# A change to a kernel

A Trainium2 kernel in raw Bass for eight cores. Each change is traced through the code before it is run; then its result is given, and at the end why.

## The inputs

From the reference program:

~~~python
D_MODEL = 2048
BATCH = 1
SEQ = 8192
DEPTH = 1
DEC_BATCH = 32
DEC_SEQ = 4
PAST_LEN = 16384
D_MIX = D_MODEL
D_ATTN = D_MIX // 2
D_CHUNK = D_MIX - D_ATTN
HEAD_DIM = 64
N_HEADS_A = D_ATTN // HEAD_DIM
CHUNK = 128
GROUP_WIDTH_B = 128
N_GROUPS_B = D_CHUNK // GROUP_WIDTH_B
DILATIONS = ((128, 1), (512, 4), (2048, 16))
MAX_WINDOW = 2048
BLOCK = 128
ROPE_THETA = 10000.0
EPS = 1e-6
NEG_INF = -1e30
SPLITS = (D_ATTN, 2 * D_ATTN, 3 * D_ATTN, 4 * D_ATTN, 4 * D_ATTN + D_CHUNK, 4 * D_ATTN + 2 * D_CHUNK)
D_IN = 4 * D_ATTN + 3 * D_CHUNK
def setup_inputs(seed: int = 0) -> dict:
    key = jax.random.key(seed)
    ks = jax.random.split(key, 14)
    wb = min(MAX_WINDOW, PAST_LEN)
    nrm = jax.random.normal
    f32 = jnp.float32
    return {
        'x_prompt': nrm(ks[0], (BATCH, SEQ, D_MODEL), f32),
        'x_sample': nrm(ks[1], (DEC_BATCH, DEC_SEQ, D_MODEL), f32),
        'cache_k': nrm(ks[2], (DEPTH, DEC_BATCH, wb, N_HEADS_A, HEAD_DIM), f32),
        'cache_v': nrm(ks[3], (DEPTH, DEC_BATCH, wb, N_HEADS_A, HEAD_DIM), f32),
        'norm_g': 1.0 + 0.02 * nrm(ks[4], (DEPTH, D_MODEL), f32),
        'w_in': nrm(ks[5], (DEPTH, D_MODEL, D_IN), f32) * D_MODEL ** -0.5,
        'ln_g': 1.0 + 0.02 * nrm(ks[6], (DEPTH, D_CHUNK), f32),
        'ln_b': 0.02 * nrm(ks[7], (DEPTH, D_CHUNK), f32),
        'w_s': nrm(ks[8], (DEPTH, N_GROUPS_B, CHUNK, CHUNK), f32) * CHUNK ** -0.5,
        'b_s': 1.0 + 0.02 * nrm(ks[9], (DEPTH, N_GROUPS_B, CHUNK), f32),
        'w_out': nrm(ks[10], (DEPTH, D_MIX, D_MODEL), f32) * D_MIX ** -0.5,
        'final_g': 1.0 + 0.02 * nrm(ks[11], (D_MODEL,), f32),
    }
~~~

## The kernel

This version passes the check below. Parts that the changes do not touch are left out, as marked.

~~~python
import numpy as np
from contextlib import ExitStack
import concourse.bass as bass
import concourse.mybir as mybir
from concourse.bass_utils import run_bass_kernel_spmd
F32, BF16 = mybir.dt.float32, mybir.dt.bfloat16
AF = mybir.ActivationFunctionType
ALU = mybir.AluOpType
AX = mybir.AxisListType
NCORES = 8
D = 2048
DIN = 7168
TOWN = 1024
THALO = 2048
EPS = 1e-6
SCALE = 0.125
C_Q, C_K, C_V, C_GA, C_U, C_VC, C_GB = 0, 1024, 2048, 3072, 4096, 5120, 6144
def sl(start, n, step):
    return slice(start, start + (n - 1) * step + 1, step)
class Arena:
    def __init__(self, ap, nwords):
        self.ap = ap
        self.n = nwords
        self.p = 0
    def f32(self, n):
        self.p = (self.p + 15) // 16 * 16
        a = self.ap[:, self.p:self.p + n]
        self.p += n
        assert self.p <= self.n, ("arena overflow", self.p, self.n)
        return a
    def bf(self, n):
        assert n % 2 == 0
        return self.f32(n // 2).bitcast(BF16)
def blk_rows(n):
    if n < 24:
        return 128, (n % 8) * 128
    return 16, 1024
PIECES = [C_K, C_K + 512, C_V, C_V + 512, C_VC, C_VC + 512, C_U, C_U + 512, C_Q, C_Q + 512]
SLOT = [1, 2, 0, 3, 1, 2, 0, 1, 2, 0]
SLOT_USE = [SLOT[:p].count(SLOT[p]) for p in range(10)]
PREV_PIECE = [max([q for q in range(p) if SLOT[q] == SLOT[p]], default=None) for p in range(10)]
CBLK = [24] + list(range(16, 24))
TSPLIT = ((0, 352), (352, 344), (696, 344))
def tile_list():
    def nat(n, p):
        return (p, n, blk_rows(n)[1], blk_rows(n)[0])
# ... lines 47 to 56 left out
TILES = tile_list()
NT = len(TILES)
LAST_OF_P = [max(k for k, t in enumerate(TILES) if t[0] == p) for p in range(10)]
FIRST_OF_P = [min(k for k, t in enumerate(TILES) if t[0] == p) for p in range(10)]
ROPES = [k for k, t in enumerate(TILES) if t[0] in (0, 1, 8, 9)]
ROPE_OF = {k: r for r, k in enumerate(ROPES)}
NKR = sum(1 for k in ROPES if TILES[k][0] < 2)
KVT = [k for k, t in enumerate(TILES) if t[0] < 4]
VSCR = [k for k in KVT if TILES[k][0] >= 2 and TILES[k][1] < 24]
VSCR_OF = {k: i for i, k in enumerate(VSCR)}
OWN = [k for k in KVT if TILES[k][1] >= 16]
OWN_OF = {k: i for i, k in enumerate(OWN)}
OWNK = [k for k in OWN if TILES[k][0] < 2]
OWNV = [k for k in OWN if TILES[k][0] >= 2]
LAST_READ = {n: max(k for k in KVT if TILES[k][1] == n) for n in range(25)}
LAST_ROPE_OF_BLK = {n: max(ROPE_OF[k] for k in KVT if TILES[k][1] == n and TILES[k][0] < 2) for n in range(25)}
MULS = [k for k, t in enumerate(TILES) if t[0] in (6, 7)]
MUL_OF = {k: q for q, k in enumerate(MULS)}
FIRST_MID = next(k for k, t in enumerate(TILES) if t[1] == 8)
GCOLS = [('b', 0), ('b', 1)]
# ... lines 77 to 79 left out
GTILES = [(kind, c, t0, nt) for (kind, c) in GCOLS for (t0, nt) in TSPLIT]
NG = len(GTILES)
GPIECES = [(kind, 2 * q) for q in range(4) for kind in ('b', 'a')]
GPIECE_LAST = [max(g for g, t in enumerate(GTILES) if t[0] == kind and t[1] in (c, c + 1)) for (kind, c) in GPIECES]
def order_p():
    ev = [('W', 0), ('W', 1)]
    st = dict(x=0, s=0, t=0, fr=0)
    def build(n):
        while st['x'] <= min(n + 2, 24):
            ev.append(('X', st['x']))
            st['x'] += 1
            if st['x'] <= 2:
                ev.append(('S', st['s']))
                st['s'] += 1
        while st['s'] <= min(n + 1, 24):
            ev.append(('S', st['s']))
            st['s'] += 1
        ev.append(('T', n))
        st['t'] = n + 1
    roped = []
    muls = []
    for k, (p, b, t0, nt) in enumerate(TILES):
# ... lines 102 to 112 left out
        ev.append(('N', k))
        if roped and k - roped[0] >= 2:
            ev.append(('F', ROPE_OF[roped.pop(0)]))
        ev.append(('E', k))
        if k in ROPE_OF:
            roped.append(k)
        for q in range(4, 10):
            if k == LAST_OF_P[PREV_PIECE[q]] + 1:
                ev.append(('W', q))
        if FIRST_MID <= k and (k - FIRST_MID) % 9 == 0 and (k - FIRST_MID) // 9 < 8:
            ev.append(('PC', (k - FIRST_MID) // 9))
        if k == LAST_OF_P[7] + 4:
            ev.append(('PG', 0))
        if k == LAST_OF_P[8] + 1:
            ev.append(('PG', 1))
        if k == NT - 1:
            ev.append(('PG', 2))
        if k == LAST_OF_P[3]:
            while roped:
                ev.append(('F', ROPE_OF[roped.pop(0)]))
            ev.append(('CI', 0))
        if p in (4, 5):
            pos = CBLK.index(b)
            if p == 4 and pos >= 1:
                ev.append(('R', pos - 1))
# ... lines 138 to 151 left out
        if k == FIRST_OF_P[7]:
            ev.append(('TQ', 0))
    while roped:
        ev.append(('F', ROPE_OF[roped.pop(0)]))
    return ev
ORDERP = order_p()
def order_a():
    chunks = [(g, j) for g in range(NG - 3) for j in range(16)]
    ev, gpos, late, made = [], 0, [], 0
    ns, np_, su = 0, 0, []
    for u in range(160):
        h, i = u // 20, u % 20
        if h < 7 and i == 10:
            ev.append(('QZ', h + 1))
        ev.append(('QK', u))
        if ns < 32 and u >= 4 + 4.65 * ns and ns - np_ < 2:
            ev.append(('SQ', ns))
            su.append(u)
            ns += 1
        if made < len(late) and late[made][0] <= u:
            ev.append(('GY', late[made][1]))
            made += 1
        n = len(chunks) * (u + 1) // 160
        while gpos < n:
            g, j = chunks[gpos]
            m = min(n - gpos, 16 - j)
            ev.append(('G', g, j, j + m))
            gpos += m
            if j + m == 16:
                ev.append(('GE', g))
                late.append((u + 1, g))
        if u >= 2:
            ev.append(('PV', u - 2))
        if np_ < ns and u >= su[np_] + 2 and 2 <= gpos % 16 <= 11:
            ev.append(('SP', np_, gpos // 16))
            np_ += 1
            if np_ % 2 == 0 and np_ // 2 + 1 < 16:
                ev.append(('CL', np_ // 2 + 1))
            if np_ == 32:
                ev.append(('WO', 8))
        if h >= 1 and i == 1:
            ev.append(('XC', h - 1))
        if h >= 1 and i in (2, 3, 4):
            ev.append(('FIN', h - 1, i - 2))
        if late and made and u >= late[0][0] + (3 if GTILES[late[0][1]][0] == 'a' else 0):
            ev.append(('GM', late.pop(0)[1]))
            made -= 1
        if h >= 1 and i == 4:
            ev.append(('WO', h - 1))
        if gpos >= 16 * (GPIECE_LAST[5] + 1) and ('WO', 9) not in ev:
            ev.append(('WO', 9))
    ev += [('PV', 158), ('PV', 159), ('XC', 7)]
    ev += [('GY', g) for _, g in late[made:]]
    ev += [('GM', g) for _, g in late]
    for g in range(NG - 3, NG):
        ev += [('G', g, 0, 16), ('GE', g), ('GY', g)]
        if g == NG - 3:
            ev += [('FIN', 7, part) for part in range(3)]
    ev += [('GM', g) for g in range(NG - 3, NG)]
    assert np_ == 32, np_
    order = [e[0] + str(e[1]) for e in ev if e[0] in ('GE', 'GY', 'GM')]
    assert all(order.index('GY%d' % g) < order.index('GE%d' % (g + 1)) for g in range(NG - 1))
    assert all(order.index('GM%d' % g) < order.index('GY%d' % (g + 3)) for g in range(NG - 3))
    return ev
ORDERA = order_a()
SLOTS = [(e[0], e[1]) for e in ORDERA if e[0] in ('QK', 'SQ')]
SLOT_OF = {e: n for n, e in enumerate(SLOTS)}
SP_TILE = {e[1]: e[2] for e in ORDERA if e[0] == 'SP'}
SP_BEFORE = {g: max([it for it in SP_TILE if SP_TILE[it] < g], default=None) for g in range(NG)}
def build_program():
    nc = bass.Bass("TRN2", target_bir_lowering=False)
    def din(name, shape, dt=F32):
        return nc.dram_tensor(name, list(shape), dt, kind="ExternalInput").ap()
    def dout(name, shape, dt=F32):
        return nc.dram_tensor(name, list(shape), dt, kind="ExternalOutput").ap()
# ... lines 227 to 252 left out
    kscr = nc.dram_tensor("kscr", [4, 1024, 1024], BF16, kind="Internal").ap()
    vscr = nc.dram_tensor("vscr", [3072, 8 * 192], BF16, kind="Internal").ap()
    w_in_v = w_in.rearrange("(j p) c -> p j c", p=128)
    w_out_v = w_out.rearrange("(j p) c -> p j c", p=128)
    NW = 53200
    with ExitStack() as es:
        arena_t = es.enter_context(nc.sbuf_tensor("arena", [128, NW], F32))
        ps = es.enter_context(nc.psum_tensor("ps", [128, 4096], F32))
        psb = ps[:, :].bitcast(BF16)
        def sem(name):
            return es.enter_context(nc.semaphore(name))
        def sems(name, n):
            return [sem("%s%d" % (name, i)) for i in range(n)]
        A = Arena(arena_t, NW)
# ... lines 267 to 271 left out
        KT = A.bf(8 * 3072).rearrange("p (h t) -> p h t", h=8)
# ... lines 273 to 275 left out
        QTA = A.bf(8 * 1040).rearrange("p (h t) -> p h t", h=8)
        CT = A.bf(8 * 1040).rearrange("p (h t) -> p h t", h=8)
# ... lines 278 to 288 left out
        A.p = aq_mark
# ... lines 290 to 294 left out
        A.p = aq_mark
# ... lines 296 to 299 left out
        A.p = s3_mark
# ... lines 301 to 309 left out
        A.p = s3_mark
# ... lines 311 to 316 left out
        A.p = wm_mark
# ... lines 318 to 324 left out
        os_ = [A.f32(16) for _ in range(2)]
        assert A.p <= ln_mark
        A.p = ln_mark
        Vt = A.bf(37 * 192).rearrange("p (m c) -> p m c", m=37)
        KTsP = A.bf(8 * 128).rearrange("p (h t) -> p h t", h=8)
        A.p = s3_mark
        PTf = [A.bf(512) for _ in range(3)]
        QZ = [A.bf(2 * 1024).rearrange("p (e t) -> p e t", e=2) for _ in range(2)]
        rD = A.f32(1024)
        gx = A.f32(352)
        gc = A.f32(352)
        gy = [A.bf(352) for _ in range(3)]
        assert A.p <= wm_mark
        wg_marks = [r_mark + 4096, r_mark + 6144, r_mark + 8192]
        WG = []
        for a in wg_marks:
            A.p = a
            WG.append(A.bf(16 * 256).rearrange("p (j c) -> p j c", j=16))
        KTq, Vc, WoK = [], [], []
        for a in (r_mark + 10240, r_mark + 2048):
# ... lines 345 to 349 left out
        A.p = wg_marks[2]
        WoG = [A.bf(2048), A.bf(2048)]
        A.p = r_mark
        XYc = [A.f32(1024) for _ in range(2)]
        A.p = xnT_mark
# ... lines 355 to 357 left out
        A.p = ln_mark
        fgb = A.f32(2048)
        def wo_rows(j):
            if 8 <= j < 15:
                return [KT[:, j - 8, 0:1024], KT[:, j - 8, 1024:2048]]
            if j == 15 or j < 2:
                a = {15: 0, 0: 2, 1: 4}[j]
                return [KT[:, a, 2048:3072], KT[:, a + 1, 2048:3072]]
            r = WoK[j - 2] if j < 6 else WoG[j - 6]
            return [r[:, 0:1024], r[:, 1024:2048]]
        XY = ps[:, 0:2048].rearrange("p (e t) -> p e t", e=2)
# ... lines 369 to 416 left out
        s_qzc = sem("qz_copied")
        s_g = sem("gate_full")
        s_gex = sem("gate_exp_step")
        s_gf = sem("gate_bank_free")
        s_gm = sem("gate_mul_done")
        s_wg = sems("wg_in", 3)
        s_sgs = sem("gate_samp_done")
        s_sgm = sem("gate_samp_mul_done")
        s_xc = sem("acc_x_copied")
        s_yc = sem("acc_y_copied")
        s_gx = sem("gate_copied")
        s_qk = sem("qk_done")
        s_exp = sem("exp_done")
        s_pt = sem("pt_done")
        s_pv = sem("pv_done")
        s_ln = sem("ln_done")
        s_rd = sem("rd_done")
        s_fm = sem("fin_mul_done")
        s_kc = sems("kc_in", 2)
        s_vc = sems("vc_in", 2)
# ... lines 437 to 454 left out
        def x_src(n):
            if n < 16:
                return x_halo[n * 128:(n + 1) * 128, :]
            return x_own[(n - 16) * 128:(n - 15) * 128, :] if n < 24 else x_samp[:, :]
        def own_src(b):
            return x_own[b * 128:(b + 1) * 128, :] if b < 8 else x_samp[:, :]
        def own_rows(b):
            return 128 if b < 8 else 16
        def nbank(k):
            return ps[:, (4 + k % 2) * 512:(5 + k % 2) * 512]
        def pst_of(n):
            return psb[:, (n % 2) * 2048:(n % 2 + 1) * 2048].rearrange("p (j t) -> p j t", j=16)
        def pk_of(r):
            s = r % 2
            return psb[:, (6 + s) * 1024:(6 + s) * 1024 + 512].rearrange("p (i t) -> p i t", i=4)
        def rope_bufs(r):
            s = r % 2
            return (raw[s], rt[s], rtmp[s], rob[s]) if r < NKR else (rawq[s], rtq[s], rtmpq[s], robq[s])
        def rope_tab(k):
            p, n, t0, nt = TILES[k]
            return tabs[n % 8] if p < 2 else tabq[:, n - 16, :]
        def rope_dst(k):
            p, n, t0, nt = TILES[k]
            h4 = 4 * (p % 2)
            if p >= 8:
                return QTA[:, h4:h4 + 4, t0:t0 + nt]
            if n == 24:
                return KTs[:, h4:h4 + 4, 0:16]
            lt = n * 128 if n < 16 else 2048 + t0
            return KT[:, h4:h4 + 4, lt:lt + 128]
        def mix_ps(pos):
            return ps[:, (pos % 2) * 1024:(pos % 2) * 1024 + 8 * own_rows((pos - 1) % 9)].rearrange("p (g t) -> p g t", g=8)
        def ps_slot(n):
            return ps[:, (4 + n % 2) * 512:(5 + n % 2) * 512]
        def ps_unit(u):
            return ps_slot(SLOT_OF['QK', u])
        def ps_sample(it):
            return ps_slot(SLOT_OF['SQ', it])[:, 0:72].rearrange("p (m q) -> p m q", m=9)
        def gbank(g):
            return ps[:, (6 + g % 2) * 512:(6 + g % 2) * 512 + GTILES[g][3]]
        def sample_out(it):
            c = (6 + (SP_TILE[it] + 1) % 2) * 512
            return ps[:, c:c + 8], ps[:, c + 8:c + 16]
        def gpiece(g):
            kind, c, t0, nt = GTILES[g]
            return GPIECES.index((kind, c // 2 * 2)), 128 * (c % 2)
# ... lines 501 to 527 left out
        def unit_mask(u):
            i = u % 20
            return mtab[:, 0 if i < 4 else 1 if i == 4 else 2 if i < 12 else 3 if i < 16 else 4, :]
        def tensor_program(E):
            E.wait_ge(s_const, 32)
            for ev in ORDERP:
# ... lines 534 to 544 left out
                elif ev[0] == 'N':
# ... lines 546 to 553 left out
                    W = Wst[SLOT[p]]
# ... lines 555 to 591 left out
            for ev in ORDERA:
# ... lines 593 to 605 left out
                elif ev[0] == 'PV':
# ... lines 607 to 618 left out
                    for e in range(2):
                        for n, (vt, pc, oc) in enumerate(unit_values(u, e)):
                            ins = E.matmul(out=XY[:, e, oc], lhsT=Vt[:, vt, 64 * e:64 * e + 128], rhs=PTf[u % 3][:, pc], start=(u % 20 == 0 and n < 2), stop=False, skip_group_check=True)
                    ins.then_inc(s_pv, 1)
                elif ev[0] == 'G':
                    g, j0, j1 = ev[1], ev[2], ev[3]
                    kind, c, t0, nt = GTILES[g]
                    w, cs = gpiece(g)
                    if j0 == 0:
                        E.wait_ge(s_wg[w % 3], 16 * (w // 3 + 1))
                        if g >= 2:
                            E.wait_ge(s_gx, g - 1)
                        if SP_BEFORE[g] is not None:
                            E.wait_ge(s_sos, SP_BEFORE[g] + 1)
                    for j in range(j0, j1):
                        ins = E.matmul(out=gbank(g), lhsT=WG[w % 3][:, j, cs:cs + 128], rhs=xnT[:, j, t0:t0 + nt], start=(j == 0), stop=(j == 15))
                    if j1 == 16:
                        ins.then_inc(s_g, 1)
                elif ev[0] == 'SQ':
                    it = ev[1]
                    b, hp = it // 2 % 4, it // 8 * 2 + it % 2
# ... lines 640 to 647 left out
                elif ev[0] == 'SP':
                    it, g = ev[1], ev[2]
                    hp = it // 8 * 2 + it % 2
                    qi, sub, s = it // 2, it % 2, it % 2
                    pN, pD = sample_out(it)
                    E.wait_ge(s_sm, it + 1)
                    E.wait_ge(s_vc[qi % 2], 32 * (qi // 2 + 1))
                    if it >= 1:
                        E.wait_ge(s_sos, it)
                    if g >= 1:
                        E.wait_ge(s_gx, g)
                    for m in range(8):
                        E.matmul(out=pN, lhsT=Vc[qi % 2][:, m, 128 * sub:128 * sub + 128], rhs=PTs[s][:, m, :], start=(m == 0), stop=False)
                    E.matmul(out=pN, lhsT=Vs[0:16, hp * 128:hp * 128 + 128], rhs=PTs[s][0:16, 8, :], start=False, stop=True)
                    E.wait_ge(s_ssum, it + 1)
                    E.matmul(out=pD, lhsT=onesf, rhs=PTsum[s][:, 0:8], start=True, stop=True).then_inc(s_spv, 1)
            for b in range(9):
                nt = own_rows(b)
                if b == 0:
                    E.wait_ge(s_xc, 8)
                    E.wait_ge(s_yc, 8)
                if b == 1:
                    E.wait_ge(s_exp, len(SLOTS))
                    E.wait_ge(s_gx, NG)
                    E.wait_ge(s_sos, 32)
                if b >= 2:
                    E.wait_ge(s_yf, b - 1)
                po = ps[:, (b % 2) * 2048:(b % 2 + 1) * 2048]
                parts = [(q, j) for q in range(4) for j in range(8, 16)] + [(q, j) for q in range(4) for j in range(8)]
                if b >= 1:
                    parts = [(q, j % 16) for q in range(4) for j in range(8, 24)]
                for n, (q, j) in enumerate(parts):
                    if b == 0 and q == 0:
                        if j == 8:
                            E.wait_ge(s_gm, NG)
                            E.wait_ge(s_sgm, 1)
                        if j == 0:
                            E.wait_ge(s_fm, 32)
                        E.wait_ge(s_wo[j], 32 if j in (15, 0, 1) else 16)
                    lh = QTA[:, j, b * 128:b * 128 + nt] if j < 8 else CT[:, j - 8, b * 128:b * 128 + nt]
# ... lines 688 to 690 left out
        def scalar_program(E):
            for ev in ORDERP:
                if ev[0] == 'S':
# ... lines 694 to 697 left out
                    if n >= 2:
                        E.wait_ge(s_tr, n - 1)
                    E.activation(out=xn[n % 2][0:nt, :], in_=xst[n % 2][0:nt, :], func=AF.Square, accum_out=sm[0:nt, c0:c0 + 1]).then_inc(s_ssq, 1)
                    E.wait_ge(s_ms, n + 1)
                    E.activation(out=sm[0:nt, c0 + 2:c0 + 3], in_=sm[0:nt, c0 + 1:c0 + 2], func=AF.Sqrt).then_inc(s_sd, 1)
                elif ev[0] == 'T':
                    n = ev[1]
                    nt, tok0 = blk_rows(n)
                    E.wait_ge(s_tr, n + 1)
                    if 8 <= n < 24:
                        E.wait_ge(s_nat, LAST_READ[n - 8] + 1)
                    E.activation(out=xnT[:, 0:8, tok0:tok0 + nt], in_=pst_of(n)[:, 0:8, 0:nt], func=AF.Copy).then_inc(s_xa, 1)
                elif ev[0] == 'F':
                    r = ev[1]
                    nt = TILES[ROPES[r]][3]
                    E.wait_ge(s_ktr, r + 1)
                    if r == NKR:
                        E.wait_ge(s_vcn, 8)
                        E.wait_ge(s_vcs, 16)
                    E.activation(out=rope_dst(ROPES[r]), in_=pk_of(r)[:, :, 0:nt], func=AF.Copy).then_inc(s_kt, 1)
                elif ev[0] == 'E':
                    k = ev[1]
# ... lines 720 to 722 left out
                    if k in ROPE_OF:
# ... lines 724 to 727 left out
                        if r == NKR:
                            E.wait_ge(s_mix, 9)
                        E.activation(out=rope_bufs(r)[0][0:nt, :], in_=nbank(k)[0:nt, :], func=AF.Copy).then_inc(s_natf, 1)
                    elif p < 4:
                        if k in VSCR_OF:
# ... lines 733 to 735 left out
                            if v >= 2:
                                E.wait_ge(s_vs[v % 2], 16 * (v // 2))
                            E.activation(out=vbf[v % 2][:, :, 0:3:2, :], in_=nbank(k).rearrange("p (h e c) -> p h e c", h=4, e=2), func=AF.Copy).then_inc(s_vbf, 1)
                            if n < 16:
                                E.wait_ge(s_vbf, v + 1)
                        else:
                            E.activation(out=Vs[0:16, cc:cc + 512], in_=nbank(k)[0:16, :], func=AF.Copy).then_inc(s_vsd2, 1)
                        if k in OWN_OF:
                            o = OWN_OF[k]
                            if o >= 3:
                                E.wait_ge(s_of[o % 3], 16 * (o // 3))
                            E.activation(out=of[o % 3][0:nt, :], in_=nbank(k)[0:nt, :], func=AF.Copy).then_inc(s_vf, 1)
                            E.wait_ge(s_vf, OWNV.index(k) + 1)
                        E.sem_inc(s_natf, 1)
                    elif p < 6:
# ... lines 751 to 759 left out
                    else:
# ... lines 761 to 763 left out
                        if q >= 5:
                            E.wait_ge(s_tm, q - 4)
                        E.activation(out=sil[q % 5][:, 0:nt], in_=nbank(k)[:, 0:nt], func=AF.Gelu_apprx_tanh).then_inc(s_natf, 1)
                elif ev[0] == 'R':
                    pos = ev[1]
                    nt = own_rows((pos - 1) % 9)
                    c0 = 48 + 8 * (pos % 2)
                    E.wait_ge(s_vst, 4 * pos + 4)
                    E.activation(out=sm[0:nt, c0 + 6:c0 + 7], in_=sm[0:nt, c0 + 5:c0 + 6], func=AF.Sqrt).then_inc(s_vsd, 1)
                    if pos == 1:
                        E.wait_ge(s_vsf, 1)
                        E.wait_ge(s_xfree, 1)
                        E.activation(out=vcn[0:16, 8, :], in_=vco[0][0:16, :], func=AF.Copy).then_inc(s_vns, 1)
            for ev in ORDERA:
                if ev[0] == 'QK':
# ... lines 779 to 782 left out
                    if u >= 3:
                        E.wait_ge(s_pv, u - 2)
                    E.activation(out=PTf[u % 3], in_=ps_unit(u), func=AF.Exp, scale=SCALE).then_inc(s_exp, 1)
                elif ev[0] == 'XC':
                    hp = ev[1]
                    E.wait_ge(s_pv, 20 * (hp + 1))
                    if hp >= 1:
                        E.wait_ge(s_fm, 4 * hp)
                    E.activation(out=XYc[0], in_=XY[:, 0, :], func=AF.Copy).then_inc(s_xc, 1)
                elif ev[0] == 'FIN' and ev[2] == 0:
                    hp = ev[1]
                    E.wait_ge(s_xc, hp + 1)
                    if hp >= 1:
                        E.wait_ge(s_fm, 4 * hp)
                    E.activation(out=rD[0:64, :], in_=XYc[0][64:128, :], func=AF.Ln).then_inc(s_ln, 1)
                elif ev[0] == 'FIN' and ev[2] == 1:
                    hp = ev[1]
                    E.wait_ge(s_yc, hp + 1)
                    E.activation(out=rD[64:128, :], in_=XYc[1][0:64, :], func=AF.Ln).then_inc(s_ln, 1)
                elif ev[0] == 'FIN':
                    hp = ev[1]
                    E.wait_ge(s_ln, 2 * hp + 2)
                    E.activation(out=rD, in_=rD, func=AF.Exp, scale=-1.0).then_inc(s_rd, 1)
                elif ev[0] == 'GE':
                    g = ev[1]
                    nt = GTILES[g][3]
                    x = gx[:, 0:nt]
                    E.wait_ge(s_gx, g + 1)
                    if g >= 1:
                        E.wait_ge(s_gf, g)
                    E.activation(out=x, in_=gc[:, 0:nt], func=AF.Exp, scale=-1.0).then_inc(s_gex, 1)
                    E.wait_ge(s_gex, 3 * g + 1)
                    E.activation(out=x, in_=x, func=AF.Ln, bias=1.0).then_inc(s_gex, 1)
                    E.wait_ge(s_gex, 3 * g + 2)
                    E.activation(out=x, in_=x, func=AF.Exp, scale=-1.0).then_inc(s_gex, 1)
                elif ev[0] == 'SQ':
                    it = ev[1]
                    s = it % 2
                    E.wait_ge(s_qk, SLOT_OF['SQ', it] + 1)
                    if it >= 2:
                        E.wait_ge(s_spv, it - 1)
                    E.activation(out=PTs[s], in_=ps_sample(it), func=AF.Exp, scale=SCALE).then_inc(s_exp, 1)
            for b in range(9):
                nt = own_rows(b)
                s = b % 2
                c = 20 + 4 * s
                E.wait_ge(s_yf, b + 1)
                E.activation(out=xst3[s][0:nt, :], in_=yf[s][0:nt, :], func=AF.Square, accum_out=sm[0:nt, c:c + 1]).then_inc(s_yss, 1)
                E.wait_ge(s_yms, b + 1)
                E.activation(out=sm[0:nt, c + 2:c + 3], in_=sm[0:nt, c + 1:c + 2], func=AF.Sqrt).then_inc(s_ysd, 1)
        def vector_program(E):
            E.wait_ge(s_gbc, 16)
            for ev in ORDERP:
                if ev[0] == 'S':
# ... lines 837 to 839 left out
                    E.wait_ge(s_ssq, n + 1)
                    E.tensor_scalar(out=sm[0:nt, c0 + 1:c0 + 2], in0=sm[0:nt, c0:c0 + 1], scalar1=1.0 / D, scalar2=EPS, op0=ALU.mult, op1=ALU.add).then_inc(s_ms, 1)
                    E.wait_ge(s_sd, n + 1)
                    E.reciprocal(out=sm[0:nt, c0 + 3:c0 + 4], in_=sm[0:nt, c0 + 2:c0 + 3]).then_inc(s_rstd, 1)
                    E.wait_ge(s_rstd, n + 1)
                    E.scalar_tensor_tensor(out=xn[n % 2][0:nt, :], in0=xst[n % 2][0:nt, :], scalar=sm[0:nt, c0 + 3:c0 + 4], in1=gbc[0:nt, :],
                                           op0=ALU.mult, op1=ALU.mult).then_inc(s_xn, 1)
                elif ev[0] == 'T':
                    n = ev[1]
# ... lines 849 to 853 left out
                elif ev[0] == 'E' and ev[1] in ROPE_OF:
# ... lines 855 to 861 left out
                    SN = tb[0:nt, 64:96].unsqueeze(1).to_broadcast([nt, 8, 32])
                    SP = tb[0:nt, 96:128].unsqueeze(1).to_broadcast([nt, 8, 32])
# ... lines 864 to 868 left out
                    if r >= 2:
                        E.wait_ge(s_rob, r - 1)
                        ok = [o for o in OWNK if ROPE_OF[o] <= r - 2]
                        if ok:
                            E.wait_ge(s_rof, len(ok))
                    E.tensor_tensor(out=tm4[0:nt, :, 0, :], in0=rw4[0:nt, :, 1, :], in1=SN, op=ALU.mult).then_inc(s_rtmp, 1)
                    E.tensor_tensor(out=tm4[0:nt, :, 1, :], in0=rw4[0:nt, :, 0, :], in1=SP, op=ALU.mult).then_inc(s_rtmp, 1)
                    E.wait_ge(s_rt, r + 1)
                    E.wait_ge(s_rtmp, 2 * r + 2)
# ... lines 878 to 880 left out
                elif ev[0] == 'E' and TILES[ev[1]][0] == 5:
# ... lines 882 to 888 left out
                    E.wait_ge(s_vst, 4 * pos + 1)
                    E.tensor_scalar(out=sm[0:nt, c0 + 3:c0 + 4], in0=sm[0:nt, c0 + 2:c0 + 3], scalar1=1.0 / 1024, scalar2=None, op0=ALU.mult).then_inc(s_vst, 1)
                    E.wait_ge(s_vst, 4 * pos + 2)
                    if pos == 0:
# ... lines 893 to 905 left out
                    E.wait_ge(s_vsq, pos + 1)
                    E.tensor_scalar(out=sm[0:nt, c0 + 5:c0 + 6], in0=sm[0:nt, c0 + 4:c0 + 5], scalar1=1.0 / 1024, scalar2=EPS, op0=ALU.mult, op1=ALU.add).then_inc(s_vst, 1)
                elif ev[0] == 'R':
                    pos = ev[1]
# ... lines 910 to 915 left out
                    E.scalar_tensor_tensor(out=vco[pos % 2][0:nt, :], in0=vcc[pos % 2][0:nt, :], scalar=sm[0:nt, c0 + 7:c0 + 8], in1=lng[0:nt, :],
                                           op0=ALU.mult, op1=ALU.mult).then_inc(s_vco, 1)
                elif ev[0] == 'M':
                    pos = ev[1]
# ... lines 920 to 930 left out
                elif ev[0] == 'D':
# ... lines 932 to 937 left out
                    c = CT[:, 4 * (p % 2) + cb, t0:t0 + nt]
                    E.tensor_tensor(out=c, in0=c, in1=sil[q % 5][:, 0:nt], op=ALU.mult).then_inc(s_tm, 1)
            E.memset(QsBD.rearrange("p b h q -> p (b h q)"), 0.0).then_inc(s_qs, 1)
            E.wait_ge(s_kt, len(ROPES))
            E.memset(QZ[0][64:128, 0], 0.0).then_inc(s_qz, 1)
            E.memset(QZ[0][0:64, 1], 0.0).then_inc(s_qz, 1)
            for h in range(2):
                E.tensor_copy(out=QZ[0][64 * h:64 * h + 64, h], in_=QTA[64 * h:64 * h + 64, 0, 0:1024]).then_inc(s_qzc, 1)
            E.memset(KTsP.rearrange("p h t -> p (h t)"), 0.0).then_inc(s_qs, 1)
            E.wait_ge(s_qs, 2)
            for b in range(4):
                E.tensor_copy(out=QsBD[0:64, b, :, 0:4], in_=QTA[0:64, :, 1024 + 4 * b:1028 + 4 * b]).then_inc(s_qs, 1)
                E.tensor_copy(out=QsBD[64:128, b, :, 4:8], in_=QTA[64:128, :, 1024 + 4 * b:1028 + 4 * b]).then_inc(s_qs, 1)
            E.tensor_copy(out=KTsP[:, :, 0:16], in_=KTs).then_inc(s_qs, 1)
            E.wait_ge(s_mkin, 16)
            E.wait_ge(s_mtin, 16)
            for ev in ORDERA:
                if ev[0] == 'QZ':
# ... lines 956 to 960 left out
                        E.wait_ge(s_qk, SLOT_OF['QK', 20 * hp - 21] + 1)
                    for e in range(2):
                        E.tensor_copy(out=QZ[hp % 2][64 * e:64 * e + 64, e], in_=QTA[64 * e:64 * e + 64, hp, 0:1024]).then_inc(s_qzc, 1)
                elif ev[0] == 'XC':
                    hp = ev[1]
                    E.wait_ge(s_pv, 20 * (hp + 1))
                    if hp >= 1:
                        E.wait_ge(s_fm, 4 * hp)
                    E.tensor_copy(out=XYc[1], in_=XY[:, 1, :]).then_inc(s_yc, 1)
                elif ev[0] == 'GE':
                    g = ev[1]
                    nt = GTILES[g][3]
                    E.wait_ge(s_g, g + 1)
                    if g >= 1:
                        E.wait_ge(s_gf, g)
                    E.tensor_copy(out=gc[:, 0:nt], in_=gbank(g)).then_inc(s_gx, 1)
                elif ev[0] == 'QK':
                    u = ev[1]
                    E.wait_ge(s_exp, SLOT_OF['QK', u] + 1)
                    E.tensor_tensor(out=PTf[u % 3], in0=PTf[u % 3], in1=unit_mask(u), op=ALU.mult).then_inc(s_pt, 1)
                elif ev[0] == 'GY':
                    g = ev[1]
                    nt = GTILES[g][3]
                    E.wait_ge(s_gex, 3 * g + 3)
                    if g >= 3:
                        E.wait_ge(s_gm, g - 2)
                    E.tensor_tensor(out=gy[g % 3][:, 0:nt], in0=gc[:, 0:nt], in1=gx[:, 0:nt], op=ALU.mult).then_inc(s_gf, 1)
                elif ev[0] == 'GM':
                    g = ev[1]
                    kind, c, t0, nt = GTILES[g]
                    y = gy[g % 3][:, 0:nt]
                    E.wait_ge(s_gf, g + 1)
                    if kind == 'b':
                        a = CT[:, c, t0:t0 + nt]
                        E.tensor_tensor(out=a, in0=a, in1=y, op=ALU.mult).then_inc(s_gm, 1)
                    else:
                        E.wait_ge(s_fm, 4 * (c + 1))
                        nq = min(nt, 1024 - t0)
                        if nq < nt:
                            E.tensor_copy(out=SGs[:, c, :], in_=y[:, nq:nt]).then_inc(s_sgs, 1)
                        a = QTA[:, c, t0:t0 + nq]
                        E.tensor_tensor(out=a, in0=a, in1=y[:, 0:nq], op=ALU.mult).then_inc(s_gm, 1)
                elif ev[0] == 'SQ':
                    it = ev[1]
                    b, s = it // 2 % 4, it % 2
                    E.wait_ge(s_exp, SLOT_OF['SQ', it] + 1)
                    E.tensor_tensor(out=PTs[s], in0=PTs[s], in1=masks[:, b], op=ALU.mult).then_inc(s_sm, 1)
                    E.wait_ge(s_sm, it + 1)
                    E.tensor_reduce(out=PTsum[s][:, 0:8], in_=PTs[s].rearrange("p m q -> p q m"), axis=AX.X, op=ALU.add).then_inc(s_ssum, 1)
                elif ev[0] == 'SP':
# ... lines 1011 to 1016 left out
                    if it >= 2:
                        E.wait_ge(s_sout, 2 * (it - 1))
                    E.tensor_tensor(out=os_[s][:, 0:8], in0=pN, in1=rDs[s][:, 0:8], op=ALU.mult).then_inc(s_sos, 1)
            E.wait_ge(s_sgs, 8)
            E.wait_ge(s_sout, 64)
            E.tensor_tensor(out=QTA[:, :, 1024:1040], in0=QTA[:, :, 1024:1040], in1=SGs, op=ALU.mult).then_inc(s_sgm, 1)
            E.wait_ge(s_fg, 16)
            for b in range(9):
# ... lines 1025 to 1033 left out
                E.wait_ge(s_yss, b + 1)
                E.tensor_scalar(out=sm[0:nt, c + 1:c + 2], in0=sm[0:nt, c:c + 1], scalar1=1.0 / D, scalar2=EPS, op0=ALU.mult, op1=ALU.add).then_inc(s_yms, 1)
                E.wait_ge(s_ysd, b + 1)
                E.reciprocal(out=sm[0:nt, c + 3:c + 4], in_=sm[0:nt, c + 2:c + 3]).then_inc(s_yr, 1)
                E.wait_ge(s_yr, b + 1)
                E.scalar_tensor_tensor(out=yf[s][0:nt, :], in0=yf[s][0:nt, :], scalar=sm[0:nt, c + 3:c + 4], in1=fgb[0:nt, :],
                                       op0=ALU.mult, op1=ALU.mult).then_inc(s_yn, 1)
        def load_gate(E, w):
            kind, c = GPIECES[w]
            c0 = (C_GB if kind == 'b' else C_GA) + 128 * c
            E.dma_start(out=WG[w % 3], in_=w_in_v[:, :, c0:c0 + 256]).then_inc(s_wg[w % 3], 16)
        def load_cache_v(E, qi):
            cs = slice(256 * (qi // 4), 256 * (qi // 4) + 256)
            E.dma_start(out=Vc[qi % 2][:, 0:4, :], in_=cv[qi % 4, 1536:2048, cs].rearrange("(i r) c -> i r c", r=4)).then_inc(s_vc[qi % 2], 16)
            E.dma_start(out=Vc[qi % 2][:, 4:8, :], in_=cv[qi % 4, :, cs].rearrange("(i r) c -> i r c", r=16)[:, 0:4]).then_inc(s_vc[qi % 2], 16)
        def load_cache_kt(E, qi):
            cs = slice(256 * (qi // 4), 256 * (qi // 4) + 256)
            E.dma_start_transpose(out=KTq[qi % 2], in_=kscr[qi % 4, :, cs]).then_inc(s_kc[qi % 2], 16)
        def cast_cache(E, b, part):
            if part == 0:
                E.dma_start(out=kscr[b, 0:512, :].rearrange("(r i) c -> r i c", r=4), in_=ck[b, 1536:2048, :].rearrange("(i r) c -> r i c", r=4)).then_inc(s_pck, 16)
            else:
                E.dma_start(out=kscr[b, 512:1024, :].rearrange("(r i) c -> r i c", r=4), in_=ck[b].rearrange("(i r) c -> r i c", r=16)[0:4]).then_inc(s_pck, 16)
        def gpsimd_program(E):
# ... lines 1058 to 1061 left out
            for ev in ORDERP:
# ... lines 1063 to 1069 left out
                elif ev[0] == 'E' and ev[1] in ROPE_OF:
# ... lines 1071 to 1074 left out
                    C = rope_tab(k)[0:nt, 0:64].unsqueeze(1).to_broadcast([nt, 8, 64])
# ... lines 1076 to 1082 left out
                    E.tensor_tensor(out=rt_.rearrange("p (h f) -> p h f", h=8)[0:nt], in0=raw_.rearrange("p (h f) -> p h f", h=8)[0:nt], in1=C,
                                    op=ALU.mult).then_inc(s_rt, 1)
                    if k in OWN_OF:
                        o = OWN_OF[k]
# ... lines 1087 to 1124 left out
            for ev in ORDERA:
                if ev[0] == 'CL':
                    qi = ev[1]
                    E.wait_ge(s_spv, 2 * (qi - 1))
                    load_cache_v(E, qi)
                elif ev[0] == 'SP':
                    it = ev[1]
                    b, hp, s = it // 2 % 4, it // 8 * 2 + it % 2, it % 2
                    E.wait_ge(s_sos, it + 1)
                    for e in range(2):
                        a = QTA[64 * e:64 * e + 64, hp, 1024 + 4 * b:1028 + 4 * b]
                        E.tensor_copy(out=a, in_=os_[s][64 * e:64 * e + 64, 4 * e:4 * e + 4]).then_inc(s_sout, 1)
                elif ev[0] == 'FIN' and ev[2] == 2:
                    hp = ev[1]
                    E.wait_ge(s_rd, hp + 1)
                    for e in range(2):
                        npp = slice(64 * e, 64 * e + 64)
                        for par in range(2):
                            cs = slice(512 * par, 512 * par + 512)
                            E.tensor_tensor(out=QTA[npp, hp, sl(par, 512, 2)], in0=XYc[e][npp, cs], in1=rD[npp, cs], op=ALU.mult).then_inc(s_fm, 1)
                elif ev[0] == 'GE':
                    for w in range(3, 8):
                        if ev[1] == GPIECE_LAST[w - 3] + 1:
                            E.wait_ge(s_g, GPIECE_LAST[w - 3] + 1)
                            load_gate(E, w)
                elif ev[0] == 'WO':
                    if ev[1] < 7:
                        E.wait_ge(s_qk, SLOT_OF['QK', 20 * ev[1] + 19] + 1)
                    elif ev[1] == 8:
                        E.wait_ge(s_spv, 32)
                    else:
                        E.wait_ge(s_g, GPIECE_LAST[5] + 1)
                    for j in {0: (8,), 1: (9, 15), 2: (10,), 3: (11, 0), 4: (12,), 5: (13, 1), 6: (14,), 8: (2, 3, 4, 5), 9: (6, 7)}[ev[1]]:
                        halves = wo_rows(j)
# ... lines 1159 to 1161 left out
                        else:
                            whole = KT[:, j - 8, 0:2048] if j >= 8 else WoK[j - 2] if j < 6 else WoG[j - 6]
                            E.dma_start(out=whole, in_=w_out_v[:, j, :]).then_inc(s_wo[j], 16)
        def load_v(E, hp, part):
            cs = slice(hp * 192, hp * 192 + 192)
            if part == 0:
                E.dma_start(out=Vt[:, 0:16, :], in_=vscr[0:2048, cs].rearrange("(k r) c -> k r c", r=16)).then_inc(s_vin[0], 16)
            elif part == 1:
                E.dma_start(out=Vt[:, 16:25, :], in_=vscr[1920:3072, cs].rearrange("(m p) c -> p m c", p=128)).then_inc(s_vin[1], 16)
            else:
                for m in range(3):
                    E.dma_start(out=Vt[:, 25 + 4 * m:29 + 4 * m, :], in_=vscr[1536 + 512 * m:2048 + 512 * m, cs].rearrange("(k r) c -> k r c", r=4)).then_inc(s_vin[2], 16)
        def sync_program(E):
            E.dma_start(out=gbc, in_=norm_g.partition_broadcast(128)).then_inc(s_gbc, 16)
            for ev in ORDERP:
# ... lines 1177 to 1185 left out
                elif ev[0] == 'E':
# ... lines 1187 to 1193 left out
                    if k in OWN_OF:
                        o = OWN_OF[k]
                        if p < 2:
                            dst = k_own[t0:t0 + 128, cc:cc + 512] if n < 24 else k_samp[:, cc:cc + 512]
                            E.wait_ge(s_rof, OWNK.index(k) + 1)
                        else:
                            dst = v_own[t0:t0 + 128, cc:cc + 512] if n < 24 else v_samp[:, cc:cc + 512]
                            E.wait_ge(s_vf, OWNV.index(k) + 1)
                        E.dma_start(out=dst, in_=of[o % 3][0:nt, :]).then_inc(s_of[o % 3], 16)
                elif ev[0] == 'CI':
# ... lines 1204 to 1233 left out
            E.dma_start(out=fgb, in_=final_g.partition_broadcast(128)).then_inc(s_fg, 16)
            E.wait_ge(s_g, NG)
            for b in range(11):
                if b < 9:
# ... lines 1238 to 1252 left out
        def _(E):
            tensor_program(E)
        @block.scalar
        def _(E):
            scalar_program(E)
        @block.vector
        def _(E):
            vector_program(E)
        @block.gpsimd
        def _(E):
            gpsimd_program(E)
        @block.sync
        def _(E):
            sync_program(E)
# ... lines 1267 to 1280 left out
        cs, sn = np.cos(ang).astype(np.float32), np.sin(ang).astype(np.float32)
# ... lines 1282 to 1286 left out
    gpos = 1024 * c - 2048 + np.arange(3072)
# ... lines 1288 to 1313 left out
_CACHE = {}
def kernel(x_prompt, x_sample, cache_k, cache_v, norm_g, w_in, ln_g, ln_b, w_s, b_s, w_out, final_g):
# ... lines 1316 to 1358 left out
    R = res.results
# ... lines 1360 to 1369 left out
~~~

## The check

Each version is built for the chip and then run in the instruction-level simulator with its race detector on. The run must end, and the outputs must be finite and agree with the reference within bounds. A version can fail by a data race, a semaphore race, a deadlock, NaN or inf, wrong values, a read of memory that it has not written, or a refusal by the build. The simulator fills memory that was never written with NaN and refuses most reads of bytes that still belong to an earlier tile. The race detector takes semaphore waits and drains, with what follows from them, as order. Queue order serves between TensorE's matmuls and transposes, except in the row-tile case below; on another engine it does not order a compute instruction's write after an earlier compute instruction's read, whatever the distance. It also counts as data races, when nothing orders them, two engines on one PSUM bank and 32-partition quadrant, reads included; two matmuls from different row tiles of one tiling mode into one bank and quadrant; and two Pool instructions in which different Q7 cores both read or both write the same 16 partitions, the cores being counted from each operand's start partition. A wait on an engine's compute instruction covers its earlier compute instructions. Most reads of SBUF or PSUM bytes last written under another tensor's name are refused, padding included.

## Change 1, to the kernel above

~~~diff
--- before.py
+++ after.py
@@ -119,8 +119,8 @@
         for q in range(4, 10):
             if k == LAST_OF_P[PREV_PIECE[q]] + 1:
                 ev.append(('W', q))
-        if FIRST_MID <= k and (k - FIRST_MID) % 9 == 0 and (k - FIRST_MID) // 9 < 8:
-            ev.append(('PC', (k - FIRST_MID) // 9))
+        if FIRST_MID <= k and (k - FIRST_MID) % 6 == 0 and (k - FIRST_MID) // 6 < 8:
+            ev.append(('PC', (k - FIRST_MID) // 6))
         if k == LAST_OF_P[7] + 4:
             ev.append(('PG', 0))
         if k == LAST_OF_P[8] + 1:
@@ -179,10 +179,10 @@
             gpos += m
             if j + m == 16:
                 ev.append(('GE', g))
-                late.append((u + 1, g))
+                late.append((u + 2, g))
         if u >= 2:
             ev.append(('PV', u - 2))
-        if np_ < ns and u >= su[np_] + 2 and 2 <= gpos % 16 <= 11:
+        if np_ < ns and u >= su[np_] + 3 and 2 <= gpos % 16 <= 11:
             ev.append(('SP', np_, gpos // 16))
             np_ += 1
             if np_ % 2 == 0 and np_ // 2 + 1 < 16:
@@ -193,7 +193,9 @@
             ev.append(('XC', h - 1))
         if h >= 1 and i in (2, 3, 4):
             ev.append(('FIN', h - 1, i - 2))
-        if late and made and u >= late[0][0] + (3 if GTILES[late[0][1]][0] == 'a' else 0):
+        if h >= 1 and i in (6, 7):
+            ev.append(('FM', h - 1, i - 6))
+        if late and made and u >= late[0][0] + (2 if GTILES[late[0][1]][0] == 'a' else 0):
             ev.append(('GM', late.pop(0)[1]))
             made -= 1
         if h >= 1 and i == 4:
@@ -206,11 +208,13 @@
     for g in range(NG - 3, NG):
         ev += [('G', g, 0, 16), ('GE', g), ('GY', g)]
         if g == NG - 3:
-            ev += [('FIN', 7, part) for part in range(3)]
+            ev += [('FIN', 7, part) for part in range(3)] + [('FM', 7, e) for e in range(2)]
     ev += [('GM', g) for g in range(NG - 3, NG)]
     assert np_ == 32, np_
     order = [e[0] + str(e[1]) for e in ev if e[0] in ('GE', 'GY', 'GM')]
-    assert all(order.index('GY%d' % g) < order.index('GE%d' % (g + 1)) for g in range(NG - 1))
+    assert all(order.index('GY%d' % g) < order.index('GE%d' % (g + 2)) for g in range(NG - 2))
+    closed = {e[1]: n for n, e in enumerate(ev) if e[0] == 'FM'}
+    assert all(closed[GTILES[e[1]][1]] < n for n, e in enumerate(ev) if e[0] == 'GM' and GTILES[e[1]][0] == 'a')
     assert all(order.index('GM%d' % g) < order.index('GY%d' % (g + 3)) for g in range(NG - 3))
     return ev
 ORDERA = order_a()
@@ -331,8 +335,7 @@
         PTf = [A.bf(512) for _ in range(3)]
         QZ = [A.bf(2 * 1024).rearrange("p (e t) -> p e t", e=2) for _ in range(2)]
         rD = A.f32(1024)
-        gx = A.f32(352)
-        gc = A.f32(352)
+        gx = [A.f32(352) for _ in range(2)]
         gy = [A.bf(352) for _ in range(3)]
         assert A.p <= wm_mark
         wg_marks = [r_mark + 4096, r_mark + 6144, r_mark + 8192]
@@ -424,7 +427,6 @@
         s_sgm = sem("gate_samp_mul_done")
         s_xc = sem("acc_x_copied")
         s_yc = sem("acc_y_copied")
-        s_gx = sem("gate_copied")
         s_qk = sem("qk_done")
         s_exp = sem("exp_done")
         s_pt = sem("pt_done")
@@ -627,7 +629,7 @@
                     if j0 == 0:
                         E.wait_ge(s_wg[w % 3], 16 * (w // 3 + 1))
                         if g >= 2:
-                            E.wait_ge(s_gx, g - 1)
+                            E.wait_ge(s_gf, g - 1)
                         if SP_BEFORE[g] is not None:
                             E.wait_ge(s_sos, SP_BEFORE[g] + 1)
                     for j in range(j0, j1):
@@ -655,7 +657,7 @@
                     if it >= 1:
                         E.wait_ge(s_sos, it)
                     if g >= 1:
-                        E.wait_ge(s_gx, g)
+                        E.wait_ge(s_gf, g)
                     for m in range(8):
                         E.matmul(out=pN, lhsT=Vc[qi % 2][:, m, 128 * sub:128 * sub + 128], rhs=PTs[s][:, m, :], start=(m == 0), stop=False)
                     E.matmul(out=pN, lhsT=Vs[0:16, hp * 128:hp * 128 + 128], rhs=PTs[s][0:16, 8, :], start=False, stop=True)
@@ -668,7 +670,7 @@
                     E.wait_ge(s_yc, 8)
                 if b == 1:
                     E.wait_ge(s_exp, len(SLOTS))
-                    E.wait_ge(s_gx, NG)
+                    E.wait_ge(s_gf, NG)
                     E.wait_ge(s_sos, 32)
                 if b >= 2:
                     E.wait_ge(s_yf, b - 1)
@@ -806,11 +808,11 @@
                 elif ev[0] == 'GE':
                     g = ev[1]
                     nt = GTILES[g][3]
-                    x = gx[:, 0:nt]
-                    E.wait_ge(s_gx, g + 1)
-                    if g >= 1:
-                        E.wait_ge(s_gf, g)
-                    E.activation(out=x, in_=gc[:, 0:nt], func=AF.Exp, scale=-1.0).then_inc(s_gex, 1)
+                    x = gx[g % 2][:, 0:nt]
+                    E.wait_ge(s_g, g + 1)
+                    if g >= 2:
+                        E.wait_ge(s_gf, g - 1)
+                    E.activation(out=x, in_=gbank(g), func=AF.Exp, scale=-1.0).then_inc(s_gex, 1)
                     E.wait_ge(s_gex, 3 * g + 1)
                     E.activation(out=x, in_=x, func=AF.Ln, bias=1.0).then_inc(s_gex, 1)
                     E.wait_ge(s_gex, 3 * g + 2)
@@ -967,24 +969,24 @@
                     if hp >= 1:
                         E.wait_ge(s_fm, 4 * hp)
                     E.tensor_copy(out=XYc[1], in_=XY[:, 1, :]).then_inc(s_yc, 1)
-                elif ev[0] == 'GE':
-                    g = ev[1]
-                    nt = GTILES[g][3]
-                    E.wait_ge(s_g, g + 1)
-                    if g >= 1:
-                        E.wait_ge(s_gf, g)
-                    E.tensor_copy(out=gc[:, 0:nt], in_=gbank(g)).then_inc(s_gx, 1)
                 elif ev[0] == 'QK':
                     u = ev[1]
                     E.wait_ge(s_exp, SLOT_OF['QK', u] + 1)
                     E.tensor_tensor(out=PTf[u % 3], in0=PTf[u % 3], in1=unit_mask(u), op=ALU.mult).then_inc(s_pt, 1)
+                elif ev[0] == 'FM':
+                    hp, e = ev[1], ev[2]
+                    npp = slice(64 * e, 64 * e + 64)
+                    E.wait_ge(s_rd, hp + 1)
+                    for par in range(2):
+                        cs = slice(512 * par, 512 * par + 512)
+                        E.tensor_tensor(out=QTA[npp, hp, sl(par, 512, 2)], in0=XYc[e][npp, cs], in1=rD[npp, cs], op=ALU.mult).then_inc(s_fm, 1)
                 elif ev[0] == 'GY':
                     g = ev[1]
                     nt = GTILES[g][3]
                     E.wait_ge(s_gex, 3 * g + 3)
                     if g >= 3:
                         E.wait_ge(s_gm, g - 2)
-                    E.tensor_tensor(out=gy[g % 3][:, 0:nt], in0=gc[:, 0:nt], in1=gx[:, 0:nt], op=ALU.mult).then_inc(s_gf, 1)
+                    E.tensor_tensor(out=gy[g % 3][:, 0:nt], in0=gbank(g), in1=gx[g % 2][:, 0:nt], op=ALU.mult).then_inc(s_gf, 1)
                 elif ev[0] == 'GM':
                     g = ev[1]
                     kind, c, t0, nt = GTILES[g]
@@ -1134,14 +1136,6 @@
                     for e in range(2):
                         a = QTA[64 * e:64 * e + 64, hp, 1024 + 4 * b:1028 + 4 * b]
                         E.tensor_copy(out=a, in_=os_[s][64 * e:64 * e + 64, 4 * e:4 * e + 4]).then_inc(s_sout, 1)
-                elif ev[0] == 'FIN' and ev[2] == 2:
-                    hp = ev[1]
-                    E.wait_ge(s_rd, hp + 1)
-                    for e in range(2):
-                        npp = slice(64 * e, 64 * e + 64)
-                        for par in range(2):
-                            cs = slice(512 * par, 512 * par + 512)
-                            E.tensor_tensor(out=QTA[npp, hp, sl(par, 512, 2)], in0=XYc[e][npp, cs], in1=rD[npp, cs], op=ALU.mult).then_inc(s_fm, 1)
                 elif ev[0] == 'GE':
                     for w in range(3, 8):
                         if ev[1] == GPIECE_LAST[w - 3] + 1:
~~~

### Trace

1. Hunks in order.
 - `order_p`: the 'PC' events come every 6 tiles instead of 9 (count still 0 to 7).
 - `order_a`: GY is scheduled two units after GE instead of one. SP comes three units after SQ instead of two. New 'FM' events appear at i = 6, 7. GM of kind 'a' waits two units after its late mark instead of three. The tail gains FM for head 7. One assert is loosened to GE(g+2) and one is added on FM before GM.
 - Buffers: `gx` becomes two tiles of 352 words, and `gc` goes.
 - Semaphore `s_gx` goes. The three tensor waits on it (G, SP, output b == 1) become waits on `s_gf`.
 - Scalar GE reads `gbank(g)` directly. Vector GE (the copy) is removed. Vector gains FM, and GY reads `gbank(g)`.
 - GpSimd FIN part 2 is removed, so `s_fm` is now incremented by Vector.

2. The 'PC' spacing. The events fall at FIRST_MID + 0, 6, ..., 42. The consumers on GpSimd are in left-out lines, so whether timing matters there cannot be read. The casts write kscr in DRAM and count on `s_pck`, and the total number is unchanged. Nothing printed breaks.

3. Space for `gx`. Before: 352 + 352 words for gx and gc. After: 2 × 352. The sum and the alignment are identical, so `assert A.p <= wm_mark` is unaffected.

4. The size of the schedule is needed before the loops. `GPIECES` has 8 pieces of two columns, and `s_sgs` is waited to 8, so there are 8 'a' columns beside 8 'b' ones. With three TSPLIT parts each, NG = 48. Then `chunks` has 45 × 16 = 720 entries and `n = 720 * (u + 1) // 160`, which is floor(4.5(u+1)). The order of columns after ('b',0), ('b',1) is left out, but tiles 0 to 5 are of kind 'b'.

5. The new gate chain by hand.
 - Tile 0 sits in bank 6. Scalar GE waits `s_g >= 1`, then Exp from PSUM into gx[0], then Ln and Exp in place, each behind `s_gex`.
 - GY(0) waits `s_gex >= 3`, multiplies gbank(0) (the only PSUM input) by gx[0] into gy[0], and raises `s_gf` to 1.
 - G(2) reuses bank 6 after `s_gf >= 1`, and GE(2) reuses gx[0] after `s_gf >= 1`.
 - Could Scalar and Vector meet on one bank here? GY(g) follows the third activation, and the Exp that reads the bank is the first, so they are ordered. The operands are legal.

6. FM on Vector. `E.wait_ge(s_rd, hp + 1)` covers rD. XYc[0] and XYc[1] are each covered through the Ln steps, which waited on `s_xc` and `s_yc`, with `s_ln` before `s_rd`. The partition starts 0 or 64 match across both inputs. Counting 4 per head keeps `s_fm` at 32, so the later waits 4*hp, 4*(c+1) and 32 are reachable. GM of kind 'a' waits on FM of its own engine, and the new assert demands FM first. Its result for 'a' tiles depends on the left-out column order. For a0 at g = 6 (if that column comes third) GE falls at u = 24 and GM at 28, after FM at 26 and 27.

7. Now the moved wait in SP. The old line was `E.wait_ge(s_gx, g)`, met by the copy in Vector GE(g-1). The new line is `E.wait_ge(s_gf, g)`, met only by Vector GY(g-1). Does GY(g-1) always precede SP(it, g) in Vector's order? No assert compares SP with GY, so the first trips are run.

8. gpos after each unit: u=0: 4, 1: 9, 2: 13, 3: 18, 4: 22, 5: 27, 6: 31, 7: 36, 8: 40, 9: 45.
 - GE(0) occurs at u = 3, and late gets (5, 0). At u = 5 GY(0) is appended, then GM(0), and late empties with made = 0.
 - SQ(0) needs u >= 4, so su[0] = 4. SP(0) needs u >= 7 and 2 <= gpos % 16 <= 11.
 - At u = 7 gpos passes 32: events G(1,15,16), GE(1), late (9, 1), then G(2,0,4). gpos is 36, 36 % 16 = 4. The SP test holds, so ('SP', 0, 2) is appended at u = 7.
 - GY(1) is appended at u = 9, since `late[made][0] <= u` needs 9.
 So the order is GE(1), SP(0, 2), ..., GY(1).

9. Who waits on whom at that point? The tensor queue reaches SP(0, 2) and executes `E.wait_ge(s_gf, 2)`, because g = 2. `s_gf` stands at 1 from GY(0). The second increment is GY(1), two units later in Vector's program.
 Vector meanwhile reaches its own SP(0) first. Part of that branch is left out, but its last line reads `in0=pN`, the PSUM result of tensor's SP(0), and the only printed signal that follows those matmuls is `.then_inc(s_spv, 1)` at their end. A passing version has to hold Vector there until `s_spv >= 1`. Tensor cannot raise it before `s_gf` reaches 2, and Vector cannot raise `s_gf` before it leaves SP(0). The cycle is closed.

10. Can another party break it? Scalar finishes GE(1), since `s_g` is 2, and then stops at the exp of QK(8), which tensor has not issued. GpSimd's SP(0) waits `s_sos >= 1`, which Vector raises after SP(0). Nothing else increments `s_gf`. Are earlier items ready? Tensor's G(2) needs `s_gf >= 1`, met at GY(0), and Vector's QK(7) is served by tensor's QK(7), issued before its SP. Both engines do arrive. In the old order the same SP(0, 2) followed the copy GE(1) at u = 7, which is why it ran.

11. Remaining places, briefly. The output stage waits `s_gf >= NG` for banks 6 and 7, which covers all readers of the gates. The loosened assert on GE(g+2) is satisfied early: GY(1) at u = 9, GE(2) at u = 10. `load_gate` still waits on `s_g`.

12. Weighing: the gate data path and FM close on their semaphores, and the left-out column order only touches the build-time assert on 'a' tiles. The cycle in steps 8 to 9 depends on no timing, since both queues are in program order. The expected result is a stop at the first sample SP, with tensor waiting on `gate_bank_free` and Vector on the SP result.

Verdict before the run: it deadlocks (chance of passing: 3 in 100).

### Result

The version deadlocked.

~~~text
DeadlockException: Deadlock detected!
simulate(): machine quiescent with 5 timeline(s) still parked — deadlock:
  Core 0: DVE waits for PE, PE waits for DVE.
  Core 0: DVE is stuck at I-11020 (EventSemaphore, just before kernel.py:1017): s_pv_done (Sem189) is 0 and must be >= 1. PE I-4249 (Matmult, kernel.py:665) would add 1, but comes 11 instructions after I-4238, where PE is stuck; 31 more instructions would add to it.
  Core 0: PE is stuck at I-4238 (EventSemaphore, just before kernel.py:662): gate_bank_free (Sem167) is 1 and must be >= 2. DVE I-11033 (TensorTensor, kernel.py:989) would add 1, but comes 13 instructions after I-11020, where DVE is stuck; 46 more instructions would add to it.
  Core 0: PL is stuck at I-12457 (EventSemaphore, just before kernel.py:1138): s_os_done (Sem191) is 0 and must be >= 1. DVE I-11023 (TensorTensor, kernel.py:1021) would add 1, but comes 3 instructions after I-11020, where DVE is stuck; 31 more instructions would add to it.
  Core 0: SP is stuck at I-12921 (EventSemaphore, just before kernel.py:1053): qk_done (Sem176) is 9 and must be >= 12. PE I-4251 (Matmult, kernel.py:606) would add 1, but comes 13 instructions after I-4238, where PE is stuck; 182 more instructions would add to it.
  Core 0: ACT is stuck at I-8928 (EventSemaphore, just before kernel.py:787): qk_done (Sem176) is 9 and must be >= 10. PE I-4251 (Matmult, kernel.py:606) would add 1, but comes 13 instructions after I-4238, where PE is stuck; 182 more instructions would add to it.
~~~

## Trying a fix

Steps 7 to 9 found this: PE at `gate_bank_free` 1 of 2, DVE at `s_pv_done` 0 of 1. SP must follow GY of tile g - 1. With that guard, bound 11 leaves six units per 32, too few for `assert np_ == 32`; bound 13 leaves ten.

~~~diff
--- before.py
+++ after.py
@@ -183,5 +183,5 @@
         if u >= 2:
             ev.append(('PV', u - 2))
-        if np_ < ns and u >= su[np_] + 3 and 2 <= gpos % 16 <= 11:
+        if np_ < ns and u >= su[np_] + 3 and 2 <= gpos % 16 <= 13 and ('GY', gpos // 16 - 1) in ev:
             ev.append(('SP', np_, gpos // 16))
             np_ += 1
~~~

Every SP now follows the GY whose count PE awaits. Usable units lie at most four apart, under the 4.65 pace of SQ, so no SQ is delayed: SP 0 falls at u = 9 and SP 31 at u = 154, and 32 are placed. The next tile in that bank still waits for `s_sos`. The risk is a second fault that the early stop hid, in FM or in left-out lines. Chance of passing: 87 in 100.

The patched version passed the check.

The run confirms the guard and the wider bound together: all 32 SPs are placed and the check passes, though not on a chip. Neither half was run alone. The patch cures the fault: `E.wait_ge(s_gf, g)` stays, and GY(g-1) now precedes SP. It gives up the early SP(0) at unit 7 and lets SP fall later within a gate tile.

## Why change 1 failed

The rule comes from the code: every engine runs its branches in `ORDERA` order, and a `wait_ge` holds all later instructions on that queue. So the instruction that raises a count must not stand, on its own queue, behind one that needs work which the waiting engine issues only after the wait.

Before the change `s_gx` was raised at GE(g-1), and `gpos // 16` reaches g only once that event is in the list. After it, `s_gf` is raised at GY(g-1). For SP(0, 2) that is GY(1) at unit 9, while the SP stands at unit 7. Vector is held at its own SP(0) for the matmuls that PE issues only after its wait on `s_gf`.

A chip would hang too, since the engines synchronise only through semaphores, as the Trainium skill's architecture page says (not run).

The trace in hindsight. The forecast of a deadlock was right, and steps 7 to 9 decided it. The NG = 48 of step 4 agrees with the message: one GY done, one named and 46 more. Step 10's stop at the exp of QK(8) agrees with `qk_done` 9 against 10.

Step 9 inferred Vector's wait on `s_spv` from left-out lines; the message confirms it as `s_pv_done` >= 1. Steps 2, 4 and 6 left the PC consumers and the column order open. The patched version keeps the FM assert and the PC spacing and passes, so both hold for the check, though the column order itself stays unseen. Step 10's list of parties left out the Sync queue, which the message shows parked on `qk_done` as well.

To carry over. When a wait is moved to another release of a buffer, check in the generated event order what stands before the new release on its engine's queue. None of it may need, directly or through other engines, work that the waiting engine issues only after the wait. Here Vector's SP needed such work, so GY(g-1) had to come before SP on Vector, and no assert compared the two.
